# A change to a kernel

A Trainium2 kernel in raw Bass. Each change is traced through the code before it is run; then its result is given, and at the end why.

## The inputs

From the reference program:

~~~python
D_MODEL = 1024
BATCH = 1
SEQ = 1024
DEPTH = 1
POOL_WIDTH = D_MODEL // 2
POOL_WINDOWS = (2, 4, 8, 16)
POOL_GROUP = POOL_WIDTH // len(POOL_WINDOWS)
LRU_WIDTH = D_MODEL - POOL_WIDTH
LRU_HEADS = 8
LRU_HEAD_DIM = LRU_WIDTH // LRU_HEADS
CONV_WIDTH = 4
LRU_C = 8.0
MIX_WIDTH = POOL_WIDTH + LRU_WIDTH
IN_WIDTH = POOL_WIDTH + 2 * LRU_WIDTH
D_FF = ((8 * D_MODEL // 3 + 255) // 256) * 256
EPS = 1e-6
kernel_name = "hymba_pool_rglru_block"
_drawn_inputs = setup_inputs
def setup_inputs(seed: int = 0) -> dict:
    key = jax.random.key(seed)
    ks = jax.random.split(key, 24)
    f32 = jnp.float32
    def nrm(k, shape, fan_in):
        return jax.random.normal(k, shape, f32) * (fan_in ** -0.5)
    def gain(k, shape):
        return 1.0 + 0.05 * jax.random.normal(k, shape, f32)
    x = jax.random.normal(ks[0], (BATCH, SEQ, D_MODEL), f32)
    ln1_g = gain(ks[1], (DEPTH, D_MODEL))
    w_in = nrm(ks[2], (DEPTH, D_MODEL, IN_WIDTH), D_MODEL)
    pool_w = nrm(ks[3], (DEPTH, len(POOL_WINDOWS), POOL_GROUP, POOL_GROUP), POOL_GROUP)
    pool_scale = 1.0 + 0.1 * jax.random.normal(ks[4], (DEPTH, POOL_WIDTH), f32)
    conv_w = nrm(ks[5], (DEPTH, CONV_WIDTH, LRU_WIDTH), CONV_WIDTH)
    conv_b = 0.02 * jax.random.normal(ks[6], (DEPTH, LRU_WIDTH), f32)
    w_a = nrm(ks[7], (DEPTH, LRU_HEADS, LRU_HEAD_DIM, LRU_HEAD_DIM), LRU_HEAD_DIM)
    b_a = 0.02 * jax.random.normal(ks[8], (DEPTH, LRU_WIDTH), f32)
    w_i = nrm(ks[9], (DEPTH, LRU_HEADS, LRU_HEAD_DIM, LRU_HEAD_DIM), LRU_HEAD_DIM)
    b_i = 0.02 * jax.random.normal(ks[10], (DEPTH, LRU_WIDTH), f32)
    u = jax.random.uniform(ks[11], (DEPTH, LRU_WIDTH), f32, minval=0.9, maxval=0.999)
    s = u ** (1.0 / LRU_C)
    lam = jnp.log(s) - jnp.log1p(-s)
    gn_pool_g = gain(ks[12], (DEPTH, POOL_WIDTH))
    gn_lru_g = gain(ks[13], (DEPTH, LRU_WIDTH))
    w_out = nrm(ks[14], (DEPTH, MIX_WIDTH, D_MODEL), MIX_WIDTH)
    ln2_g = gain(ks[15], (DEPTH, D_MODEL))
    w_ffn_gate = nrm(ks[16], (DEPTH, D_MODEL, D_FF), D_MODEL)
    w_ffn_up = nrm(ks[17], (DEPTH, D_MODEL, D_FF), D_MODEL)
    w_ffn_down = nrm(ks[18], (DEPTH, D_FF, D_MODEL), D_FF)
    lnf_g = gain(ks[19], (D_MODEL,))
    return {"x": x, "ln1_g": ln1_g, "w_in": w_in, "pool_w": pool_w, "pool_scale": pool_scale,
            "conv_w": conv_w, "conv_b": conv_b, "w_a": w_a, "b_a": b_a, "w_i": w_i, "b_i": b_i,
            "lam": lam, "gn_pool_g": gn_pool_g, "gn_lru_g": gn_lru_g, "w_out": w_out,
            "ln2_g": ln2_g, "w_ffn_gate": w_ffn_gate, "w_ffn_up": w_ffn_up,
            "w_ffn_down": w_ffn_down, "lnf_g": lnf_g}
def setup_inputs(seed=0):
    import zlib
    import numpy as np
    out = dict(_drawn_inputs(seed))
    spreads = {}
    factors = {'b_a': 21.86, 'b_i': 8.0}
    for name, (base, spread) in spreads.items():
        noise = np.random.default_rng([zlib.crc32(name.encode()), seed]).standard_normal(out[name].shape)
        drawn = base * np.exp(spread * noise) if base else spread * noise
        out[name] = __import__('jax').numpy.asarray(drawn.astype(out[name].dtype))
    for name, factor in factors.items():
        out[name] = (out[name] * factor).astype(out[name].dtype)
    return out
~~~

## The kernel

This version passes the check below. Parts that the changes do not touch are left out, as marked.

~~~python
from contextlib import ExitStack
import concourse.bass as bass
from concourse import mybir
F32 = mybir.dt.float32
F32R = mybir.dt.float32r
ALU = mybir.AluOpType
ACT = mybir.ActivationFunctionType
P = 128
KIB = 1024
def hymba_pool_rglru_block(nc, x, ln1_g, w_in, pool_w, pool_scale, conv_w, conv_b, w_a, b_a, w_i, b_i,
                           lam, gn_pool_g, gn_lru_g, w_out, ln2_g, w_gate, w_up, w_down, lnf_g, out):
    S, D = x.shape[1], x.shape[2]
    HALF = S // 2
    TT = S // P
    KT = D // P
    GW = pool_w.shape[1] * pool_w.shape[2]
    GT = GW // P
    TAPS = conv_w.shape[1]
    HD = w_a.shape[2]
    F = w_gate.shape[2]
    FT = F // P
    NP = FT // 2
    KH = KT // 2
    PAD = 16
    WINDOWS = (2, 4, 8, 16)
    EPS = 1e-6
    LRU_C = 8.0
    COLS = list(range(GT, 2 * GT)) + list(range(GT)) + list(range(2 * GT, 3 * GT))
    NC_IN = len(COLS)
# ... lines 30 to 36 left out
    hid_ops = nc.dram_tensor("hid_ops", [NP, 7, P, HALF], F32, kind="Internal")
    with ExitStack() as ctx:
        BASE = (nc.sbuf_base + 255) // 256 * 256
        ctx.enter_context(nc.sbuf_tensor("arena", [P, 207 * 256], F32))
        def at(name, kib, shape, dt=F32):
            return nc.alloc_sbuf_tensor_at(name, shape, dt, offset=BASE + int(kib * KIB))
# ... lines 43 to 66 left out
        RING = 4
        RING_AT = (184.25, 188.25, 192.25, 112)
# ... lines 69 to 72 left out
        def blk(j):
            return 34 + 4 * j if j < 4 else 66 + 4 * (j - 4)
# ... lines 75 to 80 left out
        def part(base, first, tokens):
            return [base + 4 * (first + k) + 2 * tokens for k in range(KH)]
# ... lines 83 to 90 left out
        FREE_END = [104, 106, 108, 110, 112, 114, 184.25, 186.25, 188.25]
        EARLY, STEPS = 4, 5
        RING_H = (FREE_RAW0 + FREE_END[0:1], FREE_B11[0:4] + FREE_END[1:2], FREE_B11[4:8] + FREE_END[2:3],
# ... lines 94 to 99 left out
        DN_AT = FREE_B21 + FREE_T3 + FREE_T1 + FREE_T4 + FREE_B22 + FREE_END[5:]
        DN_ORDER = [("11", k) for k in range(NP)] + [(b, k) for k in range(NP) for b in ("22", "12")] \
# ... lines 102 to 108 left out
        ident = at("ident", 202.5, [P, P])
        vec = at("vec", 203, [P, 64])
        invp = at("invp", 203.25, [P, PAD])
        ones = at("ones", 203.375, [P, 8])
# ... lines 113 to 121 left out
        grstd = at("grstd", 205.25, [P, 2 * TT])
        sp = at("sp", 205.5, [P, 8, GT])
        dfix = at("dfix", 205.75, [P, PAD])
        early = at("early", 205.875, [P, 8])
        vrows = at("vrows", 206, [P, P])
        psum = [ctx.enter_context(nc.psum_tensor(f"bank{b}", [P, 512], F32)) for b in range(8)]
        pj, pg, pt = psum[0:4], psum[4:6], psum[6:8]
        def sem(name):
            return ctx.enter_context(nc.semaphore(name))
# ... lines 131 to 149 left out
        w_hi_ok = sem("w_hi_ok")
        exp_ok = sem("exp_ok")
        vec_ok = sem("vec_ok")
        u_ok = sem("u_ok")
        u_first_ok = sem("u_first_ok")
# ... lines 155 to 170 left out
        dve_step = sem("dve_step")
        abs_ok, decay_ok = sem("abs_ok"), sem("decay_ok")
        diag_ok = sem("diag_ok")
        var_ok = sem("var_ok")
# ... lines 175 to 211 left out
        tail_ok = sem("tail_ok")
        VEC, row = {}, 0
        for name, rows in (("conv_w", TAPS * GT), ("conv_b", GT), ("b_a", GT), ("b_i", GT), ("lam", GT),
                           ("pool_scale", GT), ("gn_pool", GT), ("gn_lru", GT)):
            VEC[name] = row
            row += rows
        NROWS = row
        def v(name, j):
            return vec[:, VEC[name] + j:VEC[name] + j + 1]
        def f32(ap):
            return ap.bitcast(F32)
        def cols(c):
            return slice(c * P, (c + 1) * P)
        def half(i):
            return slice(i * HALF, (i + 1) * HALF)
        def padded(i):
            return slice(PAD + i * HALF, PAD + (i + 1) * HALF)
# ... lines 229 to 234 left out
        PRODUCTS = ("M1", "M6", "M2", "M7", "M5", "M4", "M3")
        A_OF = {"M1": "A11", "M6": "S2", "M2": "A12", "M7": "S3", "M5": "S1", "M4": "A22", "M3": "S4"}
        CHAIN = {"M1": 0, "M2": 0, "M6": 1, "M7": 1, "M4": 1, "M5": 2, "M3": 2}
        OPENS = ("M1", "M6", "M5")
        SECOND = ("M1", "M2", "M6", "M7", "M5", "M4", "M3")
        def products(f):
            return SECOND if f == 1 else PRODUCTS
        def entry(f, pr):
            return 4 + 7 * (f - 1) + products(f).index(pr)
        NE = 4 + 7 * (FT - 1)
        ENTRIES = [(0, a) for a in ("A11", "A12", "A21", "A22")] \
            + [(f, A_OF[pr]) for f in range(1, FT) for pr in products(f)]
        T_HI = [("T3", 0), ("T2", 0), ("T1", 0), ("T3", 1), ("T2", 1), ("T1", 1), ("T4", 0), ("T4", 1)]
        def done(n):
            return n + 2 if n < 4 else 1 if n == 4 else n + 1
        def slot(n):
            return n if n < 4 else (n - 5) % RING
        def hi_of(n):
            return x_hi if n == 4 else r_hi[slot(n)]
        def lo_of(n):
            return x_lo if n == 4 else r_lo[slot(n)]
        def before(n):
            return n - 5 if n < 9 else n - 4
        WSUMS = ("S1", "S3", "S2", "S4")
        def wsum_count(f, name):
            return 4 * (f - 1) + WSUMS.index(name) + 1
        def a_block(f, name):
            g = gu_raw[f % 2]
            if name in wsum:
                return wsum[name][:]
            return {"A11": g[:, 0, 0:KH], "A12": g[:, 0, KH:KT], "A21": g[:, 1, 0:KH], "S3": g[:, 1, 0:KH],
                    "A22": g[:, 1, KH:KT]}[name]
        def chain_bank(f, c):
            return psum[(4 if f == 1 else 3 * (f % 2)) + c]
        NSTEP = 7 * NP
        DSUM_AT = {}
# ... lines 271 to 273 left out
        DSUMS = [nk for s in sorted(DSUM_AT) for nk in DSUM_AT[s]]
        DSUM_OF = {"M6": "T2", "M7": "T3", "M5": "T1", "M4": "T4"}
        def dsum_count(name, k):
            return DSUMS.index((name, k)) + 1
        D_BLOCK = {"M1": "11", "M6": "11", "M2": "21", "M7": "12", "M5": "12", "M4": "11", "M3": "22"}
        H_STORE = ("A11", "S2", "A12", "S3", "S1", "A22", "S4")
        D_QUAD = {"M6": (0, 1), "M2": (0, 0), "M7": (1, 1), "M5": (1, 1), "M4": (1, 0), "M3": (0, 1)}
        TAIL_K = range(NP - 4, NP)
        ADD_AT = {NP * (PRODUCTS.index(pr) + 1) + STEPS - 1 + m: (pr, m)
                  for pr in ("M6", "M2", "M7", "M5", "M4") for m in range(4)}
        KEEP_QUADS = ((0, 1), (1, 1), (1, 0))
        KEEP_AT = {NP + STEPS - 1: 1, NP + STEPS: 1, NP + STEPS + 1: 1, NP + STEPS + 2: 2, NP + STEPS + 3: 2,
                   NP + STEPS + 4: 2, NP + STEPS + 5: 2, NP + STEPS + 6: 1}
        FIN_ORDER = [4, 5, 6, 7, 0, 1, 2, 3]
        def quad(m, th, dh):
            return h[:, 4 * th + m, 512 * dh:512 * dh + 512]
        BATCHES = ((4, 6), (6, TT), (0, 4))
        NB = len(BATCHES)
        FIRST_PT = ((6, 7), (0, 1), (2, 3), (4, 5))
        def pt_of(n):
            return [psum[b] for b in (FIRST_PT[n] if n < 4 else (6, 7))]
        def sq_pos(n):
            return (n + 4) % TT if n < TT else n
        UNITS = [(0, 0), (1, 0), (0, 1), (1, 1)] + [(c, i) for c in range(2, NC_IN) for i in range(2)]
        def position(c, i):
            return UNITS.index((c, i))
        U_BY_ACT = [(c, i) for c, i in UNITS if i == 1 or not POOL0 <= c < GATE0]
        def u_count(c):
            return U_BY_ACT.index((c, 1)) + 1
        def after(c):
            return max(position(c, 0), position(c, 1)) + 1
        NCONST = 3 + 4 + PAD
        block = ctx.enter_context(nc.Block())
        @block.sync
        def _(sp_q):
            def load_w_in(c):
                if c >= 2:
                    sp_q.wait_ge(w_hi_ok, c - 1)
                    sp_q.wait_ge(w_lo_ok, c - 1)
                sp_q.dma_start(w_raw[:, c % 2], w_in_v[:, :, cols(COLS[c])]).then_inc(w_in_slot[c % 2], 16)
            def load_x(t):
                sp_q.dma_start(h[:, t, :], xf[cols(t), :]).then_inc(x_in[t], 16)
# ... lines 316 to 325 left out
            for name, src in (("conv_w", conv_w[0].rearrange("t (j p) -> (t j) p", p=P)),
                              ("conv_b", conv_b.rearrange("o (j p) -> (o j) p", p=P)),
                              ("b_a", b_a.rearrange("o (j p) -> (o j) p", p=P)),
                              ("b_i", b_i.rearrange("o (j p) -> (o j) p", p=P)),
                              ("lam", lam.rearrange("o (j p) -> (o j) p", p=P)),
                              ("pool_scale", pool_scale.rearrange("o (j p) -> (o j) p", p=P)),
                              ("gn_pool", gn_pool_g.rearrange("o (j p) -> (o j) p", p=P)),
                              ("gn_lru", gn_lru_g.rearrange("o (j p) -> (o j) p", p=P))):
                sp_q.dma_start(vrows[VEC[name]:VEC[name] + src.shape[0], :], src).then_inc(rows_in, 16)
            sp_q.wait_ge(zeroed, 2)
            for wt, dst in ((w_a, gate_w[0]), (w_i, gate_w[1])):
# ... lines 337 to 354 left out
            def load_gu(f):
                for w, view in enumerate((w_gate_v, w_up_v)):
                    sp_q.dma_start(gu_raw[f % 2][:, w], view[:, :, cols(f)]).then_inc(gu_in[f % 2], 16)
# ... lines 358 to 363 left out
            def put(p, name, src):
                sp_q.dma_start(hid_ops[p, H_STORE.index(name)], src).then_inc(hid_out, 16)
            def store_first(p):
                sp_q.wait_ge(hid1_ok, 2 * p + 2)
                put(p, "A11", hid[0][0][:])
                put(p, "A12", hid[1][0][:])
            def store_second(p):
                sp_q.wait_ge(hid2_ok, 2 * p + 2)
                put(p, "A22", hid[1][1][:])
                sp_q.wait_ge(hsum_ok, 4 * p + 4)
                put(p, "S1", hsum["S1"][:])
                put(p, "S3", hid[0][1][:])
                put(p, "S2", hsum["S2"][:])
                put(p, "S4", hsum["S4"][:])
# ... lines 378 to 383 left out
            def load_h(s):
                sp_q.wait_ge(r_lo_ok, entry(FT - 2, "M3") + 1)
                sp_q.wait_ge(hid_out, 16 * 7 * (s + 1))
                sp_q.dma_start(h_raw[s][:], hid_ops[s, 0]).then_inc(h_raw_in[s], 16)
            def load_dn(lo, hi):
                for j in range(lo, hi):
                    b, k = DN_ORDER[j]
                    kh, dh = int(b[0]) - 1, int(b[1]) - 1
                    row = (2 * k + kh) * P
                    sp_q.dma_start(dn[b, k][:], w_down[0, row:row + P, 512 * dh:512 * dh + 512])\
                        .then_inc(dn_in[b, k], 16)
# ... lines 395 to 420 left out
            def step(ins):
                nonlocal steps
                steps += 1
                ins.then_inc(zeroed, 1)
                pool.wait_ge(zeroed, steps)
# ... lines 426 to 436 left out
            def split_w(c):
                pool.wait_ge(w_hi_ok, c + 1)
                pool.tensor_tensor(w_lo[c % 2][:], w_raw[:, c % 2], f32(w_hi[c % 2][:]), ALU.subtract)\
                    .then_inc(w_lo_ok, 1)
# ... lines 441 to 455 left out
            def add_lru_squares(g):
                pool.wait_ge(lsq_ok, g + 1)
                if g >= 2:
                    pool.wait_ge(ssum_ok, GT - 1 + g - 1)
                pool.tensor_tensor(ssum[1][:], ssum[1][:], rg[:], ALU.add).then_inc(ssum_ok, 1)
            add_lru_squares(1)
            def nT_lo_a(m):
                pool.wait_ge(raw_ok, 2 * m + 1)
                pool.wait_ge(n_hi_ok, 2 * (TT + m) + 1)
                pool.tensor_tensor(nT_lo[:, 0:KH, cols(m)], raw[0][:, :, cols(m)], f32(nT_hi[:, 0:KH, cols(m)]),
                                   ALU.subtract).then_inc(nlo_a_ok, 1)
            def split_entry(n):
                pool.wait_ge(r_hi_ok, n + 1)
                f, name = ENTRIES[n]
                pool.tensor_tensor(lo_of(n)[:], a_block(f, name), f32(hi_of(n)[:]), ALU.subtract)\
                    .then_inc(r_lo_ok, 1)
            for n in range(4 * TT):
                pool.wait_ge(ys_hi_ok, n + 1)
                pool.tensor_tensor(ys_lo[n % 2], y[n // (2 * TT)][:, :, cols(n % TT)], f32(ys_hi[n % 2]),
                                   ALU.subtract).then_inc(ys_lo_ok, 1)
                if n == 1:
                    add_lru_squares(2)
                if n == 2:
                    add_lru_squares(3)
                if n >= 3 * TT + 4:
                    nT_lo_a(n - 3 * TT - 4)
                if n >= 4 * TT - 3:
                    split_entry(n - 4 * TT + 3)
            for m in range(4, TT):
                nT_lo_a(m)
                if m == 5:
                    split_entry(3)
            for n in range(4, NE):
                split_entry(n)
        @block.scalar
        def _(act):
            def split_w(c):
                act.wait_ge(w_in_slot[c % 2], 16 * (c // 2 + 1))
                if c >= 2:
                    act.wait_ge(proj_ok, after(c - 2))
                act.copy(w_hi[c % 2][:], w_raw[:, c % 2]).then_inc(w_hi_ok, 1)
            def nT_hi_part(n):
                for b in range(2):
                    act.wait_ge(xT_ok, 2 * n + b + 1)
                    bank = pt_of(n)[b]
                    if n >= TT:
                        act.copy(raw[b][:, :, cols(n % TT)], bank[:].rearrange("p (k n) -> p k n", k=4))\
                            .then_inc(raw_ok, 1)
                    act.copy(nT_hi[:, 4 * b:4 * b + 4, cols(n % TT)],
                             bank[:].rearrange("p (k n) -> p k n", k=4)).then_inc(n_hi_ok, 1)
            def squares(n, t, scratch):
                if sq_pos(n) > 0:
                    act.wait_ge(sq_ok, sq_pos(n))
                src_ = h[:, t, :] if n < TT or n >= 2 * TT else h[:, t, :].rearrange("p (a b) -> p a b", a=KH)
                act.activation(scratch, src_, ACT.Square, accum_out=ssq[:, n:n + 1]).then_inc(sq_ok, 1)
            def norm_sqrt(n, lo, hi):
                act.wait_ge(var_ok, n)
                act.activation(sd[:, lo:hi], var[:, lo:hi], ACT.Sqrt).then_inc(sd_ok, 1)
            def x_squares(t):
                act.wait_ge(x_in[t], 16)
                squares(t, t, sumA[:, PAD:])
            act.dma_start(g_row[:], ln1_g.to_broadcast([P, D])).then_inc(grow_in, 16)
            act.wait_ge(consts, NCONST)
            act.activation(early[:], ones[:], ACT.Sqrt)
            nT_hi_part(0)
            nT_hi_part(1)
            split_w(0)
            nT_hi_part(2)
            nT_hi_part(3)
            split_w(1)
            x_squares(4)
            x_squares(5)
            norm_sqrt(1, *BATCHES[0])
            x_squares(6)
            x_squares(7)
            norm_sqrt(2, *BATCHES[1])
            for t in range(4):
                nT_hi_part(4 + t)
                x_squares(t)
            norm_sqrt(3, *BATCHES[2])
            act.wait_ge(vT_ok, 1)
            act.copy(vec[:, 0:NROWS], pg[0][:, 0:NROWS]).then_inc(vec_ok, 1)
            act.wait_ge(bcast_ok, 1)
            act.wait_ge(xs_ok, TT)
            act.copy(rb[:], pg[1][:]).then_inc(rb_ok, 1)
            def evacuate(c, i):
                u = position(c, i)
                act.wait_ge(proj_ok, u + 1)
                if i == 0 and c >= 2:
                    if c < POOL0 + 2:
                        act.wait_ge(xc_ok, c - 1)
                    elif c < GATE0 + 2:
                        act.wait_ge(d_ok, c - 1 - POOL0)
                    else:
                        act.wait_ge(lmul_ok, c - 1 - GATE0)
                if i == 0:
                    act.wait_ge(u_first_ok, c + 1)
                if c < POOL0:
                    if i == 0 and c == 0:
                        act.wait_ge(xT_ok, 2 * TT)
                        act.wait_ge(vec_ok, 1)
                    if i == 0 and c >= 2:
                        act.wait_ge(gates_ok, 4 * (c - 1))
                        act.wait_ge(ix_ok, c - 1)
                    if i == 0:
                        src_ = ub[c % 2][:, padded(0)]
                    else:
                        src_ = pj[u % 4][:]
                        act.copy(ub[c % 2][:, padded(i)], src_)
                    act.activation(xc[c % 2][:, half(i)], src_, ACT.Identity,
                                   bias=v("conv_b", c), scale=v("conv_w", (TAPS - 1) * GT + c)).then_inc(u_ok, 1)
                elif c < GATE0:
                    if i == 1:
                        act.copy(ub[c % 2][:, padded(i)], pj[u % 4][:]).then_inc(u_ok, 1)
                else:
                    src_ = ub[c % 2][:, padded(0)] if i == 0 else pj[u % 4][:]
                    act.activation(ub[c % 2][:, padded(i)], src_, ACT.Gelu_apprx_tanh).then_inc(u_ok, 1)
            def sigmoids(j, i):
                for g, (dst, bias) in enumerate(((rg[:], "b_a"), (ig_ring[j % 2], "b_i"))):
                    n = 4 * j + 2 * i + g
                    act.wait_ge(gates_ok, n + 1)
                    if i == 0 and g == 0 and j > 0:
                        act.wait_ge(a_ok, j)
                    if i == 0 and g == 1 and j > 1:
                        act.wait_ge(scan_ok, j - 1)
                    act.activation(dst[:, half(i)], pg[n % 2][:], ACT.Sigmoid, bias=v(bias, j)).then_inc(gate_evac, 1)
            def decay(j):
                act.wait_ge(gate_evac, 4 * j + 4)
                if j == 0:
                    act.wait_ge(decay_ok, 2)
                if j > 0:
                    act.wait_ge(scan_ok, j)
                act.activation(t2, rg[:], ACT.Tanh, scale=sp[:, 6, j:j + 1]).then_inc(t2_ok, 1)
                act.activation(ag[:], rg[:], ACT.Exp, scale=sp[:, 7, j:j + 1]).then_inc(a_ok, 1)
            def root(j):
                act.wait_ge(clamp_ok, j + 1)
                act.activation(t2, t2, ACT.Sqrt).then_inc(sqrt_ok, 1)
            def pool_squares(p):
                for i in range(2):
                    w = 2 * p + i
                    act.wait_ge(poolmm_ok, w + 1)
                    if w == 0:
                        act.wait_ge(scan_ok, GT)
                    if p >= 2 and i == 0:
                        act.wait_ge(ssum_ok, p - 1)
                    dst = ssum[0] if p == 0 else rg
                    act.activation(dst[:, half(i)], pg[w % 2][:], ACT.Square, scale=v("pool_scale", p))\
                        .then_inc(psq_ok, 1)
            def lru_squares(g):
                act.wait_ge(lmul_ok, g + 1)
                if g >= 1:
                    act.wait_ge(ssum_ok, GT - 1 + g - 1)
                dst = ssum[1] if g == 0 else rg
                act.activation(dst[:], y[1][:, g, :], ACT.Square).then_inc(lsq_ok, 1)
            def split_wo(q):
                act.wait_ge(wo_in, 16 * (q + 1))
                if q == 0:
                    act.wait_ge(poolmm_ok, 2 * GT)
                elif q == 1:
                    act.wait_ge(ss_ok, 2)
                else:
                    act.wait_ge(op_ok, TT * (q - 1))
                act.copy(wo_hi[q % 2][:], wo_raw).then_inc(wo_hi_ok, 1)
            def group_sqrt(g):
                act.wait_ge(var_ok, NB + g + 1)
                act.activation(gsd[:, g * TT:(g + 1) * TT], gvar[:, g * TT:(g + 1) * TT], ACT.Sqrt).then_inc(sd_ok, 1)
            def y_hi_part(n):
                if n == 0:
                    act.wait_ge(proj_ok, 2 * (NC_IN - 1))
                    act.wait_ge(pool_y, 2 * GT)
                if n == 2 * TT:
                    act.wait_ge(lru_y, GT)
                if n >= 2:
                    act.wait_ge(op_ok, n - 1)
                act.copy(ys_hi[n % 2], y[n // (2 * TT)][:, :, cols(n % TT)]).then_inc(ys_hi_ok, 1)
            for c, i in UNITS[0:3]:
                evacuate(c, i)
            split_w(2)
            evacuate(*UNITS[3])
            split_w(3)
            act.wait_ge(abs_ok, 1)
            act.activation(sp[:, 1], sp[:, 0], ACT.Exp, scale=-1.0).then_inc(exp_ok, 1)
            sigmoids(0, 0)
            for c in range(2, NC_IN):
                if 0 <= c - 2 < GT:
                    sigmoids(c - 2, 1)
                    decay(c - 2)
                evacuate(c, 0)
                if 0 <= c - 2 < GT:
                    root(c - 2)
                if 0 <= c - POOL0 - 2 < GT:
                    pool_squares(c - POOL0 - 2)
                if c == NC_IN - 1:
                    y_hi_part(0)
                    y_hi_part(1)
                    group_sqrt(0)
                evacuate(c, 1)
                if c + 2 < NC_IN:
                    split_w(c + 2)
                if 0 <= c - 1 < GT:
                    sigmoids(c - 1, 0)
                if c - 1 >= GATE0:
                    lru_squares(c - 1 - GATE0)
                if c == NC_IN - 2:
                    split_wo(0)
            def hi_entry(n):
                f, name = ENTRIES[n]
                if name in WSUMS:
                    act.wait_ge(wsum_ok, wsum_count(f, name))
                else:
                    act.wait_ge(gu_in[f % 2], 32 * (f // 2 + 1))
                if n >= 5:
                    act.wait_ge(ent_ok, done(before(n)))
                elif n == RING - 1:
                    act.wait_ge(op_ok, 4 * TT)
                act.copy(hi_of(n)[:], a_block(f, name)).then_inc(r_hi_ok, 1)
            lru_squares(GT - 1)
            for n in range(2, 3 * TT + 1):
                y_hi_part(n)
                if n == 5:
                    split_wo(1)
                if n == 6:
                    group_sqrt(1)
                if n == TT + 1:
                    split_wo(2)
                if n == 2 * TT + 1:
                    split_wo(3)
            for m in range(TT + 4):
                if m == 4:
                    act.wait_ge(op_ok, 3 * TT)
                if m >= 4:
                    nT_hi_part(TT + m - 4)
                if m < TT - 1:
                    y_hi_part(3 * TT + m + 1)
                if 4 <= m <= 6:
                    hi_entry(m - 4)
                if 1 <= m <= TT:
                    act.wait_ge(op_evac, 3 * TT + m)
                    squares(TT + m - 1, m - 1, raw[0][:, :, 768:1024])
                    norm_sqrt(NB + 2 + m, TT + m - 1, TT + m)
                if m == TT + 1:
                    hi_entry(3)
            def silu1(f):
                p = f // 2
                if f == 0:
                    act.wait_ge(f0_ok, 1)
                    src_ = psum[0]
                else:
                    act.wait_ge(ent_ok, done(entry(f, "M2")))
                    src_ = chain_bank(f, 0)
                if p > 0:
                    act.wait_ge(hid_out, 16 * 7 * p)
                act.activation(hid[f % 2][0][:], src_[:], ACT.Silu).then_inc(silu1_ok, 1)
            def silu2(f):
                if f == 0:
                    act.wait_ge(ent_ok, done(1))
                    src_ = psum[2]
                else:
                    act.wait_ge(c12_ok, f)
                    src_ = hid[f % 2][1]
                act.activation(hid[f % 2][1][:], src_[:], ACT.Silu).then_inc(silu2_ok, 1)
            def t_hi(g, name):
                b, half_ = {"T1": (0, 0), "T3": (0, 1), "T4": (1, 0), "T2": (1, 1)}[name]
                c = slice(HALF * half_ + 256 * g, HALF * half_ + 256 * g + 256)
                act.wait_ge(t_ok, 7 + g if name == "T4" else 3 * g + {"T1": 1, "T3": 2, "T2": 3}[name])
                if name == "T4":
                    act.wait_ge(ent_ok, done(4))
                act.copy(T_hi[b][:, :, c], raw[b][:, :, c]).then_inc(t_hi_ok, 1)
            def copy_m1(f):
                if f >= 2:
                    act.wait_ge(hid1_ok, f)
                act.wait_ge(ent_ok, done(2) if f == 1 else done(entry(f, "M1")))
                act.copy(m1[:], chain_bank(f, 0)[:]).then_inc(m1_ok, 1)
# ... lines 729 to 745 left out
            def load_h(s):
                i, k = s // NP, s % NP
                if s < STEPS:
                    act.wait_ge(r_lo_ok, NE)
                else:
                    act.wait_ge(h_lo_ok, s - STEPS + 1)
                act.wait_ge(hid_out, 16 * 7 * (k + 1))
                act.dma_start(h_raw[s % STEPS][:], hid_ops[k, i]).then_inc(h_raw_in[s % STEPS], 16)
            def split_h(s):
                act.wait_ge(h_raw_in[s % STEPS], 16 * (s // STEPS + 1))
                if s >= STEPS:
                    act.wait_ge(step_ok, s - STEPS + 1)
                else:
                    act.wait_ge(ent_ok, done(entry(FT - 1, "M1")) if s < EARLY else NE)
                act.copy(h_hi[s % STEPS][:], h_raw[s % STEPS][:]).then_inc(h_hi_ok, 1)
            def split_dn(s):
                i, k = s // NP, s % NP
                pr = PRODUCTS[i]
                if pr in ("M1", "M2", "M3"):
                    act.wait_ge(dn_in[D_BLOCK[pr], k], 16)
                else:
                    act.wait_ge(dsum_ok, dsum_count(DSUM_OF[pr], k))
                if s < STEPS:
                    act.wait_ge(ent_ok, done(entry(FT - 1, "M6")) if s < EARLY else NE)
                act.copy(d_hi[s % STEPS][:], dn[D_BLOCK[pr], k][:]).then_inc(d_hi_ok, 1)
            def keep_m1(m):
                act.wait_ge(step_ok, NP)
                if m == 0:
                    act.wait_ge(hid_out, 16 * 7 * NP)
                act.copy(keep1[m][:], psum[m][:]).then_inc(keep1_ok, 1)
# ... lines 776 to 798 left out
            def first_squares(m):
                act.wait_ge(d_evac, 4 + m + 1)
                act.activation(fin_sq[:, 0:512], quad(m, 0, 0), ACT.Square, accum_out=ssq_a[:, m:m + 1])\
                    .then_inc(sq_a_ok, 1)
                act.wait_ge(sq_a_ok, m + 1)
            def last_squares(m):
                act.wait_ge(d_evac, 20 + m + 1)
                act.wait_ge(sq_ok, 2 * TT + 4 + m)
                act.activation(fin_sq[:, 0:512], quad(m, 0, 1), ACT.Square,
                               accum_out=ssq[:, 2 * TT + 4 + m:2 * TT + 5 + m]).then_inc(sq_ok, 1)
            def scale_out(j):
                t = FIN_ORDER[j]
                c = slice(0, D if j < 4 else 512)
                act.wait_ge(fin_rstd_ok, 1 if j < 4 else j - 2)
                act.wait_ge(fin_g_ok, 4 + j + 1 if j < 4 else j - 3)
                act.activation(h[:, t, c], h[:, t, c], ACT.Copy, scale=rstd[:, 2 * TT + j:2 * TT + j + 1])\
                    .then_inc(fin_act_ok, 1)
            for s in range(EARLY, NSTEP):
# ... lines 817 to 828 left out
            def last_sqrt(m):
                norm_sqrt(NB + 2 + TT + 2 + m, 2 * TT + 4 + m, 2 * TT + 5 + m)
# ... lines 831 to 848 left out
        def _(dve):
            steps = finished = 0
            def step(ins):
                nonlocal steps
                steps += 1
                ins.then_inc(dve_step, 1)
                dve.wait_ge(dve_step, steps)
            def rsqrt(var_, sd_, out_, tmp_, ready=None):
                step(dve.reciprocal(out_, sd_))
                if out_.shape[1] == 1:
                    step(dve.scalar_tensor_tensor(out=tmp_, in0=out_, scalar=var_, in1=out_, op0=ALU.mult, op1=ALU.mult))
                else:
                    step(dve.tensor_tensor(tmp_, out_, out_, ALU.mult))
                    step(dve.tensor_tensor(tmp_, tmp_, var_, ALU.mult))
                step(dve.tensor_scalar(tmp_, tmp_, -0.5, 1.5, ALU.mult, ALU.add))
                if ready is None:
                    step(dve.tensor_tensor(out_, out_, tmp_, ALU.mult))
                else:
                    nonlocal finished
                    finished += 1
                    dve.tensor_tensor(out_, out_, tmp_, ALU.mult).then_inc(ready, 1)
                    dve.wait_ge(ready, finished)
            def variance(lo, hi):
                dve.wait_ge(sq_ok, sq_pos(hi - 1) + 1)
                dve.tensor_scalar(var[:, lo:hi], ssq[:, lo:hi], 1.0 / D, EPS, ALU.mult, ALU.add).then_inc(var_ok, 1)
            def norm_rsqrt(n, lo, hi, ready=None):
                dve.wait_ge(sd_ok, n)
                rsqrt(var[:, lo:hi], sd[:, lo:hi], rstd[:, lo:hi], tmp[:, lo:hi], ready)
            def normalise(n, xs):
                if n % TT >= 2:
                    dve.wait_ge(xT_ok, 2 * (n - 1))
                if n == 0:
                    dve.wait_ge(grow_in, 16)
                if n == TT:
                    dve.wait_ge(grow_in, 32)
                    dve.wait_ge(proj_ok, 2 * NC_IN)
                if n < 4:
                    dve.wait_ge(x_in[n], 16)
                    dve.tensor_tensor(xs[n % 2][:], h[:, n, :], g_row[:], ALU.mult).then_inc(xs_ok, 1)
                else:
                    dve.scalar_tensor_tensor(out=xs[n % 2][:], in0=h[:, n % TT, :], scalar=rstd[:, n:n + 1],
                                             in1=g_row[:], op0=ALU.mult, op1=ALU.mult).then_inc(xs_ok, 1)
            def nT_lo_part(n):
                for b in range(2):
                    dve.wait_ge(n_hi_ok, 2 * n + b + 1)
                    dst = (slice(None), slice(4 * b, 4 * b + 4), cols(n % TT))
                    dve.tensor_tensor(nT_lo[dst], pt_of(n)[b][:].rearrange("p (k n) -> p k n", k=4), f32(nT_hi[dst]),
                                      ALU.subtract).then_inc(n_lo_ok, 1)
            def first_half(c):
                u = position(c, 0)
                dve.wait_ge(proj_ok, u + 1)
                dve.wait_ge(rb_ok, 1)
                dve.tensor_tensor(ub[c % 2][:, padded(0)], pj[u % 4][:], rb[:], ALU.mult).then_inc(u_first_ok, 1)
            dve.wait_ge(consts, NCONST)
            normalise(0, xc)
            normalise(1, xc)
            normalise(2, xc)
            nT_lo_part(0)
            normalise(3, xc)
            nT_lo_part(1)
            nT_lo_part(2)
            nT_lo_part(3)
            variance(*BATCHES[0])
            norm_rsqrt(1, *BATCHES[0])
            normalise(4, xc)
            normalise(5, xc)
            variance(*BATCHES[1])
            norm_rsqrt(2, *BATCHES[1])
            normalise(6, xc)
            nT_lo_part(4)
            normalise(7, xc)
            nT_lo_part(5)
            nT_lo_part(6)
            nT_lo_part(7)
            variance(*BATCHES[2])
            norm_rsqrt(3, *BATCHES[2])
            for t in range(4):
                dve.tensor_scalar(diag[:, cols(t)], ident[:], rstd[:, t:t + 1], None, ALU.mult).then_inc(diag_ok, 1)
            first_half(0)
            first_half(1)
            def softplus():
                dve.wait_ge(vec_ok, 1)
                L = vec[:, VEC["lam"]:VEC["lam"] + GT]
                dve.scalar_tensor_tensor(out=sp[:, 0], in0=L, scalar=-1.0, in1=L, op0=ALU.mult, op1=ALU.max)\
                    .then_inc(abs_ok, 1)
                dve.wait_ge(exp_ok, 1)
                e, s1, s2, acc, pos = (sp[:, k] for k in range(1, 6))
                step(dve.tensor_scalar(s1, e, 2.0, None, ALU.add))
                step(dve.reciprocal(s1, s1))
                step(dve.tensor_tensor(s1, s1, e, ALU.mult))
                step(dve.tensor_tensor(s2, s1, s1, ALU.mult))
                step(dve.tensor_scalar(acc, s2, 1.0 / 19, None, ALU.mult))
                for k in range(17, 1, -2):
                    step(dve.scalar_tensor_tensor(out=acc, in0=acc, scalar=1.0 / k, in1=s2, op0=ALU.add, op1=ALU.mult))
                step(dve.scalar_tensor_tensor(out=acc, in0=acc, scalar=1.0, in1=s1, op0=ALU.add, op1=ALU.mult))
                step(dve.tensor_scalar(pos, L, -1.0, 0.0, ALU.mult, ALU.max))
                step(dve.scalar_tensor_tensor(out=acc, in0=acc, scalar=2.0, in1=pos, op0=ALU.mult, op1=ALU.add))
                dve.tensor_scalar(sp[:, 6], acc, LRU_C / 2, None, ALU.mult).then_inc(decay_ok, 1)
                dve.tensor_scalar(sp[:, 7], acc, -LRU_C, None, ALU.mult).then_inc(decay_ok, 1)
            def convolve(j):
                dve.wait_ge(u_first_ok, j + 1)
                dve.wait_ge(u_ok, u_count(j))
                for k in range(TAPS - 1):
                    off = PAD - (TAPS - 1) + k
                    ins = dve.scalar_tensor_tensor(out=xc[j % 2][:], in0=ub[j % 2][:, off:off + S],
                                                   scalar=v("conv_w", k * GT + j), in1=xc[j % 2][:],
                                                   op0=ALU.mult, op1=ALU.add)
                    if k < TAPS - 2:
                        step(ins)
                ins.then_inc(xc_ok, 1)
            def recur(j):
                dve.wait_ge(t2_ok, j + 1)
                dve.tensor_scalar(t2, t2, 0.0, None, ALU.max).then_inc(clamp_ok, 1)
                dve.wait_ge(sqrt_ok, j + 1)
                dve.wait_ge(a_ok, j + 1)
                step(dve.scalar_tensor_tensor(out=t2, in0=ag[:], scalar=1.0, in1=t2, op0=ALU.add, op1=ALU.mult))
                dve.wait_ge(ix_ok, j + 1)
                b = ig_ring[j % 2]
                step(dve.tensor_tensor(b, b, t2, ALU.mult))
                dve.tensor_tensor_scan(y[1][:, j, :], ag[:], b, 0.0, ALU.mult, ALU.add).then_inc(scan_ok, 1)
            def window_mean(p):
                w, src = WINDOWS[p], ub[p % 2]
                dve.wait_ge(u_first_ok, POOL0 + p + 1)
                dve.wait_ge(u_ok, u_count(POOL0 + p))
                if p == 0:
                    dve.wait_ge(scan_ok, GT - 1)
                cur, nxt, other = src, sumA, sumB
                for k in range(p + 1):
                    lag = 1 << k
                    step(dve.tensor_tensor(nxt[:, PAD:], cur[:, PAD:], cur[:, PAD - lag:PAD - lag + S], ALU.add))
                    cur, nxt, other = nxt, other, nxt
                if p >= 2:
                    dve.wait_ge(poolmm_ok, 2 * (p - 1))
                d = xc[p % 2]
                step(dve.scalar_tensor_tensor(out=d[:], in0=cur[:, PAD:], scalar=1.0 / w, in1=src[:, PAD:],
                                              op0=ALU.mult, op1=ALU.subtract))
                step(dve.scalar_tensor_tensor(out=dfix[:], in0=invp[:], scalar=1.0 / w, in1=cur[:, PAD:2 * PAD],
                                              op0=ALU.max, op1=ALU.mult))
                dve.tensor_tensor(d[:, 0:PAD], dfix[:], src[:, PAD:2 * PAD], ALU.subtract).then_inc(d_ok, 1)
            def pool_output(p):
                for i in range(2):
                    w = 2 * p + i
                    dve.wait_ge(psq_ok, w + 1)
                    dve.tensor_scalar(y[0][:, p, half(i)], pg[w % 2][:], v("pool_scale", p), v("gn_pool", p),
                                      ALU.mult, ALU.mult).then_inc(pool_y, 1)
            def gate_lru(g):
                c = GATE0 + g
                dve.wait_ge(u_ok, u_count(c))
                dve.tensor_tensor(y[1][:, g, :], y[1][:, g, :], ub[c % 2][:, PAD:], ALU.mult).then_inc(lmul_ok, 1)
            def lru_gain(g):
                dve.wait_ge(lsq_ok, g + 1)
                dve.tensor_scalar(y[1][:, g, :], y[1][:, g, :], v("gn_lru", g), None, ALU.mult).then_inc(lru_y, 1)
            def split_wo(q):
                dve.wait_ge(wo_hi_ok, q + 1)
                dve.tensor_tensor(wo_lo[q % 2][:], wo_raw, f32(wo_hi[q % 2][:]), ALU.subtract).then_inc(wo_lo_ok, 1)
            def group_variance(g):
                dve.wait_ge(ss_ok, g + 1)
                dve.tensor_scalar(gvar[:, g * TT:(g + 1) * TT], pt[g][:, 0:TT], 1.0 / GW, EPS, ALU.mult, ALU.add)\
                    .then_inc(var_ok, 1)
            def group_rsqrt(g):
                dve.wait_ge(sd_ok, NB + g + 1)
                t = slice(g * TT, (g + 1) * TT)
                rsqrt(gvar[:, t], gsd[:, t], grstd[:, t], tmp[:, 0:TT])
# ... lines 1012 to 1033 left out
            def add_projection(n):
                m, ch, g = n % TT, (n // TT) % 2, n // (2 * TT)
                dst = h[:, m, ch * 512:(ch + 1) * 512]
                dve.wait_ge(op_ok, n + 1)
                dve.scalar_tensor_tensor(out=dst, in0=pj[n % 4][:], scalar=grstd[:, g * TT + m:g * TT + m + 1],
                                         in1=dst, op0=ALU.mult, op1=ALU.add).then_inc(op_evac, 1)
# ... lines 1040 to 1052 left out
            def nT_lo_b(m):
                dve.wait_ge(raw_ok, 2 * m + 2)
                dve.wait_ge(n_hi_ok, 2 * (TT + m) + 2)
                dve.tensor_tensor(nT_lo[:, KH:KT, cols(m)], raw[1][:, :, cols(m)], f32(nT_hi[:, KH:KT, cols(m)]),
                                  ALU.subtract).then_inc(nlo_b_ok, 1)
            T_LO = [(t, g) for t in ("T2", "T3", "T1", "T4") for g in range(2)]
            def t_part(g, half_):
                return slice(HALF * half_ + 256 * g, HALF * half_ + 256 * g + 256)
            def t_sums(g):
                s1, s2 = t_part(g, 0), t_part(g, 1)
                dve.wait_ge(nlo_a_ok, 6 + 2 * g)
                dve.wait_ge(nlo_b_ok, 6 + 2 * g)
                dve.tensor_tensor(raw[0][:, :, s1], raw[0][:, :, s2], raw[0][:, :, s1], ALU.subtract).then_inc(t_ok, 1)
                dve.wait_ge(t_ok, 3 * g + 1)
                dve.tensor_tensor(raw[0][:, :, s2], raw[1][:, :, s2], raw[0][:, :, s2], ALU.subtract).then_inc(t_ok, 1)
                dve.tensor_tensor(raw[1][:, :, s2], raw[1][:, :, s2], raw[0][:, :, s1], ALU.subtract).then_inc(t_ok, 1)
            def t4_sums():
                dve.wait_ge(t_ok, 6)
                for g in range(2):
                    s1, s2 = t_part(g, 0), t_part(g, 1)
                    dve.tensor_tensor(raw[1][:, :, s1], raw[1][:, :, s1], raw[1][:, :, s2], ALU.subtract)\
                        .then_inc(t_ok, 1)
            def t_lo(name, g):
                b, half_ = {"T1": (0, 0), "T3": (0, 1), "T4": (1, 0), "T2": (1, 1)}[name]
                c = t_part(g, half_)
                dve.wait_ge(t_hi_ok, T_HI.index((name, g)) + 1)
                dve.tensor_tensor(T_lo[b][:, :, c], raw[b][:, :, c], f32(T_hi[b][:, :, c]), ALU.subtract)\
                    .then_inc(t_lo_ok, 1)
# ... lines 1081 to 1108 left out
            def hidden1(f):
                dve.wait_ge(silu1_ok, f + 1)
                if f == 0:
                    dve.wait_ge(f0_ok, 2)
                    up = psum[1]
                else:
                    dve.wait_ge(c21_ok, f)
                    up = m1
                dst = hid[f % 2][0][:]
                dve.tensor_tensor(dst, dst, up[:], ALU.mult).then_inc(hid1_ok, 1)
            def hidden2(f):
                dve.wait_ge(silu2_ok, f + 1)
                if f == 0:
                    dve.wait_ge(ent_ok, done(3))
                    up = psum[3]
                else:
                    dve.wait_ge(c22_ok, f)
                    up = u3
                dst = hid[f % 2][1][:]
                dve.tensor_tensor(dst, dst, up[:], ALU.mult).then_inc(hid2_ok, 1)
            def hidden_sums(p):
                a11, a12, a21, a22 = hid[0][0][:], hid[1][0][:], hid[0][1][:], hid[1][1][:]
                dve.wait_ge(hid1_ok, 2 * p + 2)
                dve.wait_ge(hid2_ok, 2 * p + 2)
                if p > 0:
                    dve.wait_ge(hid_out, 16 * 7 * p)
                dve.tensor_tensor(hsum["S1"][:], a21, a22, ALU.add).then_inc(hsum_ok, 1)
                dve.tensor_tensor(a21, a11, a21, ALU.subtract).then_inc(hsum_ok, 1)
                dve.wait_ge(hsum_ok, 4 * p + 1)
                dve.tensor_tensor(hsum["S2"][:], hsum["S1"][:], a11, ALU.subtract).then_inc(hsum_ok, 1)
                dve.wait_ge(hsum_ok, 4 * p + 3)
                dve.tensor_tensor(hsum["S4"][:], a12, hsum["S2"][:], ALU.subtract).then_inc(hsum_ok, 1)
            def split_h(s):
                dve.wait_ge(h_hi_ok, s + 1)
                dve.tensor_tensor(h_lo[s % STEPS][:], h_raw[s % STEPS][:], f32(h_hi[s % STEPS][:]), ALU.subtract)\
                    .then_inc(h_lo_ok, 1)
            def split_dn(s):
                i, k = s // NP, s % NP
                dve.wait_ge(d_hi_ok, s + 1)
                dve.tensor_tensor(d_lo[s % STEPS][:], dn[D_BLOCK[PRODUCTS[i]], k][:], f32(d_hi[s % STEPS][:]),
                                  ALU.subtract).then_inc(d_lo_ok, 1)
# ... lines 1150 to 1213 left out
            def add_keep():
                nonlocal keeps
                m, (th, dh) = keeps // 3, KEEP_QUADS[keeps % 3]
                keeps += 1
                dve.wait_ge(step_ok, NP)
                dve.tensor_tensor(quad(m, th, dh), psum[m][:], quad(m, th, dh), ALU.add).then_inc(keep_ok, 1)
# ... lines 1220 to 1232 left out
            def gain_first(m):
                dve.wait_ge(grow_in, 48)
                dve.wait_ge(sq_a_ok, m + 1)
                dve.tensor_tensor(quad(m, 0, 0), quad(m, 0, 0), g_row[:, 0:512], ALU.mult).then_inc(fin_g_ok, 1)
            def gain_whole(j):
                t = FIN_ORDER[j]
                dve.wait_ge(sq_ok, 2 * TT + j + 1)
                dve.tensor_tensor(h[:, t, :], h[:, t, :], g_row[:], ALU.mult).then_inc(fin_g_ok, 1)
            def last_variance(m):
                n = 2 * TT + 4 + m
                dve.wait_ge(var_a_ok, 1)
                dve.wait_ge(sq_ok, n + 1)
                dve.tensor_scalar(var[:, n:n + 1], ssq[:, n:n + 1], 1.0 / D, var_a[:, m:m + 1], ALU.mult, ALU.add)\
                    .then_inc(var_ok, 1)
            def last_scale(m):
                n = 2 * TT + 4 + m
                norm_rsqrt(NB + 2 + TT + 2 + m, n, n + 1, fin_rstd_ok)
                dve.scalar_tensor_tensor(out=quad(m, 0, 1), in0=quad(m, 0, 1), scalar=rstd[:, n:n + 1],
                                         in1=g_row[:, 512:1024], op0=ALU.mult, op1=ALU.mult).then_inc(fin_ok, 1)
# ... lines 1252 to 1288 left out
        def _(pe):
            def three_pass(bank, pairs, between=()):
                n = len(pairs)
                for k, (s_hi, s_lo, m_hi, m_lo) in enumerate(pairs):
                    pe.matmul(bank, s_lo, m_hi, start=(k == 0), stop=False)
                    pe.matmul(bank, s_hi, m_lo, start=False, stop=False)
                    ins = pe.matmul(bank, s_hi, m_hi, start=False, stop=(k == n - 1))
                    if k in between:
                        between[k]()
                return ins
            def transposes(n, xs):
                pe.wait_ge(xs_ok, n + 1)
                for b in range(2):
                    if n == TT:
                        pe.wait_ge(var_ok, NB + 2)
                    if 4 <= n <= TT:
                        pe.wait_ge(n_lo_ok, b + 1 if n == 4 else 2 * (n - 1) + b + 1)
                    elif n > TT:
                        pe.wait_ge(n_hi_ok, 2 * (n - 1) + b + 1)
                    for k in range(4):
                        ins = pe.transpose(pt_of(n)[b][:, cols(k)], xs[n % 2][:, cols(4 * b + k)], ident[:])
                    ins.then_inc(xT_ok, 1)
# ... lines 1311 to 1325 left out
            def gates(j, i):
                if i == 0:
                    pe.wait_ge(xc_ok, j + 1)
                for g in range(2):
# ... lines 1330 to 1332 left out
                    if n == 0:
                        pe.wait_ge(vec_ok, 1)
                        pe.wait_ge(rb_ok, 1)
                        pe.wait_ge(small_in, 16 * 5)
                    pe.matmul(pg[n % 2][:], gate_w[g][:, j], xc[j % 2][:, half(i)], start=True, stop=True)\
                        .then_inc(gates_ok, 1)
            def pool_product(p):
                pe.wait_ge(d_ok, p + 1)
                for i in range(2):
                    w = 2 * p + i
                    if p == 0:
                        pe.wait_ge(gate_evac, 4 * GT - 1 + i)
                    else:
                        pe.wait_ge(pool_y, w - 1)
                    pe.matmul(pg[w % 2][:], pool_ws[:, p], xc[p % 2][:, half(i)], start=True, stop=True)\
                        .then_inc(poolmm_ok, 1)
            def group_sums(g):
                pe.wait_ge(ssum_ok, (GT - 1) * (g + 1))
                for m in range(TT):
                    ins = pe.matmul(pt[g][:, m:m + 1], ssum[g][:, cols(m)], ones[:, 0:1], start=True, stop=True)
                ins.then_inc(ss_ok, 1)
# ... lines 1354 to 1376 left out
            def broadcast_roots():
                pe.wait_ge(diag_ok, 4)
                pe.matmul(pg[1][:], ones_sq[:], diag[:], start=True, stop=True).then_inc(bcast_ok, 1)
# ... lines 1380 to 1399 left out
            def product(bank, pairs, opens, closes):
                n = len(pairs)
                for j, (s_hi, s_lo, m_hi, m_lo) in enumerate(pairs):
                    pe.matmul(bank, s_lo, m_hi, start=(opens and j == 0), stop=False, skip_group_check=True)
                    pe.matmul(bank, s_hi, m_lo, start=False, stop=False, skip_group_check=True)
                    ins = pe.matmul(bank, s_hi, m_hi, start=False, stop=(closes and j == n - 1),
                                    skip_group_check=True)
                return ins
            def b_block(name, k):
                if name[0] == "T":
                    b, t = {"T1": (0, 0), "T3": (0, 1), "T4": (1, 0), "T2": (1, 1)}[name]
                    return T_hi[b][:, k, half(t)], T_lo[b][:, k, half(t)]
                kk, t = (int(name[1]) - 1) * KH + k, int(name[2]) - 1
                return nT_hi[:, kk, half(t)], nT_lo[:, kk, half(t)]
            def weight_tile(n, k):
                return hi_of(n)[:, k], lo_of(n)[:, k]
            B_OF = {"M1": "B11", "M6": "T2", "M2": "B21", "M7": "T3", "M5": "T1", "M4": "T4", "M3": "B22"}
# ... lines 1417 to 1482 left out
            def down_pair(s, m):
                j = s % STEPS
                return h_hi[j][:, cols(m)], h_lo[j][:, cols(m)], d_hi[j][:], d_lo[j][:]
# ... lines 1486 to 1514 left out
_INS = ["x", "ln1_g", "w_in", "pool_w", "pool_scale", "conv_w", "conv_b", "w_a", "b_a", "w_i", "b_i", "lam",
        "gn_pool_g", "gn_lru_g", "w_out", "ln2_g", "w_ffn_gate", "w_ffn_up", "w_ffn_down", "lnf_g"]
def kernel(**inputs):
# ... lines 1518 to 1522 left out
    for name in _INS:
        a = np.ascontiguousarray(inputs[name])
        arrays[f"in_{name}"] = a
        args.append(nc.dram_tensor(f"in_{name}", a.shape, mybir.dt.from_np(a.dtype), kind="ExternalInput").ap())
    shape = inputs["x"].shape
    args.append(nc.dram_tensor("out_dram", shape, F32, kind="ExternalOutput").ap())
# ... lines 1529 to 1532 left out
~~~

## The check

Each version is built for the chip and then run in the instruction-level simulator with its race detector on. The run must end, and the outputs must be finite and agree with the reference within bounds. A version can fail by a data race, a semaphore race, a deadlock, NaN or inf, wrong values, a read of memory that it has not written, or a refusal by the build. The simulator fills memory that was never written with NaN and refuses most reads of bytes that still belong to an earlier tile.

## Change 1, to the kernel above

~~~diff
--- before.py
+++ after.py
@@ -538,6 +538,8 @@
             act.wait_ge(bcast_ok, 1)
             act.wait_ge(xs_ok, TT)
             act.copy(rb[:], pg[1][:]).then_inc(rb_ok, 1)
+            act.wait_ge(abs_ok, 1)
+            act.activation(sp[:, 1], sp[:, 0], ACT.Exp, scale=-1.0).then_inc(exp_ok, 1)
             def evacuate(c, i):
                 u = position(c, i)
                 act.wait_ge(proj_ok, u + 1)
@@ -633,8 +635,6 @@
             split_w(2)
             evacuate(*UNITS[3])
             split_w(3)
-            act.wait_ge(abs_ok, 1)
-            act.activation(sp[:, 1], sp[:, 0], ACT.Exp, scale=-1.0).then_inc(exp_ok, 1)
             sigmoids(0, 0)
             for c in range(2, NC_IN):
                 if 0 <= c - 2 < GT:
@@ -924,13 +924,15 @@
             norm_rsqrt(3, *BATCHES[2])
             for t in range(4):
                 dve.tensor_scalar(diag[:, cols(t)], ident[:], rstd[:, t:t + 1], None, ALU.mult).then_inc(diag_ok, 1)
+            dve.wait_ge(vec_ok, 1)
+            L0 = vec[:, VEC["lam"]:VEC["lam"] + GT]
+            dve.scalar_tensor_tensor(out=sp[:, 0], in0=L0, scalar=-1.0, in1=L0, op0=ALU.mult, op1=ALU.max)\
+                .then_inc(abs_ok, 1)
             first_half(0)
             first_half(1)
             def softplus():
                 dve.wait_ge(vec_ok, 1)
                 L = vec[:, VEC["lam"]:VEC["lam"] + GT]
-                dve.scalar_tensor_tensor(out=sp[:, 0], in0=L, scalar=-1.0, in1=L, op0=ALU.mult, op1=ALU.max)\
-                    .then_inc(abs_ok, 1)
                 dve.wait_ge(exp_ok, 1)
                 e, s1, s2, acc, pos = (sp[:, k] for k in range(1, 6))
                 step(dve.tensor_scalar(s1, e, 2.0, None, ALU.add))
~~~

### Trace

1. The diff, hunk by hunk.
 - Scalar queue: `act.wait_ge(abs_ok, 1)` and the Exp `sp[:, 0]` -> `sp[:, 1]`, incrementing `exp_ok`, now stand straight after `act.copy(rb[:], pg[1][:])...rb_ok`.
 - Scalar queue: the same pair is removed from between `split_w(3)` and `sigmoids(0, 0)`.
 - Vector queue: a wait on `vec_ok` and the op writing `sp[:, 0]`, incrementing `abs_ok`, are added after the four `diag` writes and before `first_half(0)`.
 - Vector queue: that op is removed from `softplus`, which keeps its `vec_ok` and `exp_ok` waits.

2. Does a cycle arise between the queues? Scalar now blocks at `abs_ok >= 1` before any `evacuate`. Vector reaches the new op after `norm_rsqrt(3, ...)` and four `diag` ops, and there needs `vec_ok >= 1`. That comes from `act.copy(vec[:, 0:NROWS], pg[0]...)`, which precedes the new Scalar wait. Its own wait, `vT_ok`, was there before at the same place.

3. Between them Scalar waits `bcast_ok >= 1` and `xs_ok >= TT` (8). `bcast_ok` comes from `broadcast_roots`, which waits `diag_ok >= 4`; the four `diag` ops are issued before the new Vector wait. `xs_ok` reaches 8 at `normalise(7, xc)`, also earlier. So Vector's new wait needs only the vec copy, and Scalar's new wait needs only the Vector op. `vT_ok` is incremented on the tensor queue, in unprinted lines. Could that queue need `first_half` before `vT_ok`? `first_half` increments `u_first_ok` and needs `rb_ok`, which Scalar gives only after the vec copy, itself behind `vT_ok`; so the passing order already required `vT_ok` without `first_half`. No cycle there.

4. Does `first_half(0)` still get its inputs? It waits `proj_ok >= 1` and `rb_ok >= 1`. `rb_ok` is issued before Scalar's new wait. Projection needs `w_hi_ok` and `w_lo_ok` for c = 0 and 1, from `split_w(0)` and `split_w(1)`, long earlier. After Exp, Scalar runs `evacuate(0, 0)`, waiting `u_first_ok >= 1`, which Vector then gives. That closes the deadlock question as far as printed lines show.

5. Who else writes or reads the moved bytes? `sp` is at 205.5 KiB, shape [128, 8, GT], GT = 512/128 = 4: 32 fp32, 128 bytes, to 205.625. The next tiles are `dfix` at 205.75 and `early` at 205.875. `grstd` at 205.25 holds 2*8*4 = 64 bytes, to 205.3125. `vrows` starts at 206. No overlap with `sp` from these neighbours. `RING_AT` and the 34-based blocks are lower.

6. Is `lam` in `vec` when read? `vec` is filled whole by one copy of NROWS columns: 16 + 7*4 = 44, within 64, and `lam` is at row 16+12 = 28 to 31. `vec_ok` increments on that copy's completion, and the new op waits for it. The read is ordered.

7. Operands: `scalar_tensor_tensor` with in0 and in1 the same SBUF view, scalar -1.0, max: |lam|. It is the removed instruction unchanged, with both inputs in the same quadrant. Exp reads `sp[:, 0]` after `abs_ok`, writes `sp[:, 1]`, and `softplus` reads `sp[:, 1]` as `e` after `exp_ok >= 1`. `s1` is `sp[:, 2]`, `acc` `sp[:, 4]`, `pos` `sp[:, 5]`. None overwrites 0 or 1.

8. Did the removed lines carry waits that others rest on? On Scalar the old `abs_ok` wait sat before `sigmoids(0, 0)`. It implied that Vector had reached `softplus`, hence completed earlier waited work. `sigmoids(0, 0)` writes `rg` and `ig_ring[0]` after `gates_ok >= 1` and 2. Gates wait `xc_ok >= 1`, so `convolve(0)` has finished. Could `rg` or `ig_ring[0]` alias something Vector reads before `softplus`? Their addresses are unprinted; but the chain is `gates_ok` after `xc_ok`, after `convolve(0)`, whose `first_half(0)` and earlier norm work precede it. `tensor` reads of `xc` by transposes end before `xT_ok` 16, waited in `evacuate(0, 0)`.

9. The weaker case is `first_half(1)` or conv taps on `ub[1]`, which `sigmoids(0, 0)` does not touch; `evacuate(1, 0)` has its own wait `u_first_ok >= 2`. If `softplus` stood after `convolve(0)`, the old wait covered only that, and `xc_ok` covers it too. If it stood before, it covered less.

10. Does `decay(0)` keep its order? It waits `decay_ok >= 2`, given by `softplus` on `sp[:, 6]` and `sp[:, 7]`. Unchanged. In `softplus` the first op after the `exp_ok` wait has no dependence on a pending Vector write, and `acc` and `pos` are stepped.

11. Semaphore counts: `abs_ok` and `exp_ok` each get one increment and one waiter, as before. `dve_step` is untouched, since the moved op used `abs_ok`.

12. Activation table: Exp now runs after Square/Sqrt/copies. The Trainium skill says the compiler back end puts a table load before every activation that needs one, so only time changes.

13. Weighing: the riskiest new access is the early read of `lam` in `vec`, closed by `dve.wait_ge(vec_ok, 1)`; the new mutual wait is acyclic because the vec and rb copies precede it. Forecast: it passes.

Verdict before the run: it passes the check (chance of passing: 93 in 100).

### Result

The version passed the check. It also gave the right result on a Trainium2 chip.

## Why change 1 passed

A near version deadlocked:

~~~text
DeadlockException: Deadlock detected!
simulate(): machine quiescent with 30 timeline(s) still parked — deadlock:
  core 0 I-1113: parked on SemWait { wait: SyncWait { sync_type: semaphore, id: 203, ant_name: Some("decay_ok"), wait_mode: sem_ge_imm, wait_value: Some(2), wait_reg: None }, receive_overhead_ns: 8 }
  core 0 I-241: parked on SemWait { wait: SyncWait { sync_type: semaphore, id: 177, ant_name: Some("w_hi_ok"), wait_mode: sem_ge_imm, wait_value: Some(5), wait_reg: None }, receive_overhead_ns: 0 }
[cut]
~~~

From that version to this one:

~~~diff
--- before.py
+++ after.py
@@ -539,4 +539,6 @@
             act.wait_ge(xs_ok, TT)
             act.copy(rb[:], pg[1][:]).then_inc(rb_ok, 1)
+            act.wait_ge(abs_ok, 1)
+            act.activation(sp[:, 1], sp[:, 0], ACT.Exp, scale=-1.0).then_inc(exp_ok, 1)
             def evacuate(c, i):
                 u = position(c, i)
@@ -923,4 +925,8 @@
             for t in range(4):
                 dve.tensor_scalar(diag[:, cols(t)], ident[:], rstd[:, t:t + 1], None, ALU.mult).then_inc(diag_ok, 1)
+            dve.wait_ge(vec_ok, 1)
+            L0 = vec[:, VEC["lam"]:VEC["lam"] + GT]
+            dve.scalar_tensor_tensor(out=sp[:, 0], in0=L0, scalar=-1.0, in1=L0, op0=ALU.mult, op1=ALU.max)\
+                .then_inc(abs_ok, 1)
             first_half(0)
             first_half(1)
@@ -928,6 +934,4 @@
                 dve.wait_ge(vec_ok, 1)
                 L = vec[:, VEC["lam"]:VEC["lam"] + GT]
-                dve.scalar_tensor_tensor(out=sp[:, 0], in0=L, scalar=-1.0, in1=L, op0=ALU.mult, op1=ALU.max)\
-                    .then_inc(abs_ok, 1)
                 dve.wait_ge(exp_ok, 1)
                 e, s1, s2, acc, pos = (sp[:, k] for k in range(1, 6))
~~~

The easiest break is a circular wait between the Scalar and Vector queues. Scalar now stops at `act.wait_ge(abs_ok, 1)` before any `evacuate`. That wait is met because Vector writes `sp[:, 0]` before `first_half(0)`, and that write needs only `vec_ok`, which Scalar's earlier vec copy gives. The `rb` copy also comes before the stop, so `first_half` still gets `rb_ok`. The early Exp then gives `exp_ok`, which `softplus` awaits.

The near version lacks this Exp: the diff adds it in the first hunk and removes no late copy, so nothing there raises `exp_ok`. The chain is read from the code. `dve.wait_ge(exp_ok, 1)` never passes, so the two `decay_ok` increments at the end of `softplus` never occur. Scalar parks in `decay(0)` at `act.wait_ge(decay_ok, 2)`, which matches I-1113. `split_w(4)`, later in the same c = 2 trip, never raises `w_hi_ok` to 5, which matches I-241, likely on Pool's or Sync's queue.

The message shows the consequences, not the `exp_ok` wait itself, which is likely among the cut lines. The deciding rule is from the code: every awaited count needs an increment that does not itself lie behind that wait.

The trace in hindsight. Steps 2 and 3 decided it: Vector's new wait does not depend on anything behind Scalar's new wait, and step 7 paired `exp_ok` with the `softplus` read of `sp[:, 1]`. Recounting gives 128 bytes for `sp`, 44 for NROWS and columns 28 to 31 for `lam`, as written.

Step 3 left the producer of `vT_ok` open and step 4 took the projection's waits from left-out lines. Steps 8 and 9 left the addresses of `rg` and the ring, and the place of the `softplus` call, open. The passing run settles these for the simulator, and the correct chip result shows no harm in that run. Step 11 counted one increment for `exp_ok`; the near version shows the result of having none.

To carry over. When a cross-engine handshake is moved earlier, check that its increment still exists exactly once and that neither side's producer lies behind a wait that itself needs that producer.
